# A change to a kernel

A Trainium2 kernel in raw Bass. Each change is traced through the code before it is run; then its result is given, and at the end why.

## The inputs

From the reference program:

~~~python
D_MODEL = 1024
BATCH = 1
SEQ = 256
DEPTH = 2
MIX_WIDTH = D_MODEL
RWKV_WIDTH = MIX_WIDTH // 2
HEAD_SIZE = 64
RWKV_HEADS = RWKV_WIDTH // HEAD_SIZE
DECAY_LORA = 64
AAA_LORA = 64
MV_LORA = 32
GATE_LORA = 128
RWKV_COLS = 3 * RWKV_WIDTH + DECAY_LORA + AAA_LORA + GATE_LORA
POOL_WIDTH = MIX_WIDTH - RWKV_WIDTH
POOL_WINDOWS = (2, 4, 8, 16)
POOL_GROUP = POOL_WIDTH // len(POOL_WINDOWS)
IN_COLS = RWKV_COLS + POOL_WIDTH
GN_EPS = 64e-5
NORM_EPS = 1e-6
N_KEYS = 128
N_EXPERTS = N_KEYS * N_KEYS
PEER_HEADS = 8
PEER_QDIM = 256
PEER_HALF = PEER_QDIM // 2
PEER_TOPK = 16
TOK_BLOCK = 128
N_A_LAYERS = DEPTH // 2
N_B_LAYERS = DEPTH - N_A_LAYERS
D_RNN = D_MODEL
LRU_HEADS = 4
LRU_BLOCK = D_RNN // LRU_HEADS
CONV_WIDTH = 4
LRU_C = 8.0
MLA_HEADS = 16
QK_NOPE = 64
QK_ROPE = 32
V_HEAD = 64
Q_LORA = 384
KV_LORA = 256
ROPE_THETA = 10000.0
Q_BLOCK = 128
ATTN_SCALE = 1.0 / math.sqrt(QK_NOPE + QK_ROPE)
N_EXPERTS_2 = N_KEYS * N_KEYS
PEER_HALF_2 = PEER_QDIM // 2
def setup_inputs(seed=0):
    out = dict(first_inputs(seed))
    for name, value in second_inputs(seed + 1).items():
        if name != "x":
            out[name + "_2"] = value
    return out
def setup_inputs(seed=0):
    import zlib
    import numpy as np
    out = dict(_drawn_inputs(seed))
    spreads = {}
    factors = {'ln1_g': 4.77,
     'w_up': 5.05,
     'a0': 3.014,
     'a_up': 3.254,
     'vres_down': 5.455,
     'vres_mu': 6.845,
     'vres_v0': 5.183,
     'vres_up': 5.301,
     'k_k': 43.416,
     'k_a': 4.692,
     'r_k': 3.383,
     'lnx_g': 23.485,
     'lnx_b': 21.514,
     'pool_scale': 5.471,
     'ln2_g': 3.833,
     'lnf_g': 3.636,
     'norm_mix_g_2': 2.712,
     'norm_ffn_g_2': 3.09,
     'lru_ba_2': 8.0,
     'lru_bx_2': 5.598,
     'kv_ada_b_2': 5.929,
     'kv_norm_g_2': 8.0,
     'mla_kv_latent_g_2': 7.328,
     'mla_q_latent_g_2': 8.0,
     'final_g_2': 7.761}
    for name, (base, spread) in spreads.items():
        noise = np.random.default_rng([zlib.crc32(name.encode()), seed]).standard_normal(out[name].shape)
        drawn = base * np.exp(spread * noise) if base else spread * noise
        out[name] = __import__('jax').numpy.asarray(drawn.astype(out[name].dtype))
    for name, factor in factors.items():
        out[name] = (out[name] * factor).astype(out[name].dtype)
    return out
~~~

## The kernel

This version passes the check below. Parts that the changes do not touch are left out, as marked.

~~~python
from contextlib import ExitStack, contextmanager
import numpy as np
import concourse.bass as bass
from concourse import mybir
F32 = mybir.dt.float32
F32R = mybir.dt.float32r
U32 = mybir.dt.uint32
I32 = mybir.dt.int32
ALU = mybir.AluOpType
ACT = mybir.ActivationFunctionType
AX = mybir.AxisListType
P = 128
T = 256
D = 1024
DC = D // P
TT = T // P
RW = 512
G4 = RW // P
CH = 64
NCH = T // CH
HEADS = 8
TOPK = 16
KEYS = 128
EXPERTS = KEYS * KEYS
GN_EPS = 64e-5
EPS = 1e-6
DECAY = float(np.exp(-0.5))
WINDOWS = (2, 4, 8, 16)
# ... lines 29 to 58 left out
SEGS = {}
# ... lines 60 to 63 left out
def _plan():
    n = w = 0
    for l in range(4):
        mix = [[("in0", 18), ("out0", 8)], [("in1", 19), ("out1", 8)],
# ... lines 68 to 84 left out
TAKEN = {}
_e = 0
for _name in SEGS:
    TAKEN[_name] = _e
# ... lines 89 to 98 left out
AT_TAIL, IN_NORM = 2, [0, 2, 2, 4]
FOLDS_BEFORE = [0, 0, 48, 96, 160]
# ... lines 101 to 103 left out
SMALL = {"mix0": 64, "mix1": 128, "mix2": 144, "mix3": 176}
NORMS_BEFORE = {"out0": 1, "out1": 3, "lout": 6, "wo": 8}
HSPLIT = {"ffn0": 3, "ffn1": 6, "ffn2": 9, "ffn3": 13, "wo": 11}
EB = 4
POOL_FROM, POOL_TO = 2, 4
# ... lines 109 to 115 stand in the diff
              "Z0", "X1", "XT1", "Z1", "X2", "XT2", "Gm", "Z2", "X3", "XT3", "Z3", "X4", "XT4", "Z4", "XT5",
              "XA", "U0", "RpT", "Q", "W", "Y"):
    PRODUCTS += [(_name, 0), (_name, 1)]
BY_ACT = ("At", "Bt", "Kt", "Vt", "Gm", "XA", "U0")
NTH = {p: n for n, p in enumerate(PRODUCTS)}
# ... lines 121 to 141 left out
class Seen:
    def __init__(self, eng, chain):
        self.eng, self.chain_sem, self.base, self.here = eng, chain, {}, None
    def __call__(self, sem, k=1):
# ... lines 146 to 148 left out
        else:
# ... lines 150 to 152 left out
            self.eng.wait_ge(sem, at if i is None else i * per[sem.name] + at)
# ... lines 154 to 158 left out
    def link(self, ins, sem=None):
        sem = sem or self.chain_sem
        ins.then_inc(sem, 1)
        self(sem)
# ... lines 163 to 173 left out
def build(nc, x_in_dram, w_tiles, u_tiles, v_tiles, params, consts, lora, lru_w, mla_w, mla_uv, keys_t, pool_inv,
          positions, out):
    with ExitStack() as ctx:
        def sb(name, shape, dt=F32):
            return ctx.enter_context(nc.sbuf_tensor(name, shape, dt))
        def sem(name):
            return ctx.enter_context(nc.semaphore(name))
        arena = sb("arena", [P, KEYS * T])
# ... lines 182 to 185 left out
        h_hi = sb("h_hi", [P, DC, T], F32R)
        h_lo = sb("h_lo", [P, DC, T], F32R)
        par = sb("par", [P, NPAR])
        cst = sb("cst", [P, 4, P])
# ... lines 190 to 197 left out
        ps = ctx.enter_context(nc.psum_tensor("ps", [P, 8, 512], F32))
        row_sums = lambda bank: ps[:, bank:bank + 3:2, 0:1].rearrange("p t one -> p (t one)")
        rinv_all = ps[:, 2, 0:T]
        ident, ones, head_ones, iota = (cst[:, k, :] for k in range(4))
        def pcol(name):
            a, n = PCOLS[name]
            return par[:, a:a + n]
# ... lines 205 to 228 left out
        rk = carve([("A", quad), ("B", quad), ("zp", (4, T + 16)), ("rw", (15, T)), ("late", (3, D)), ("dec", quad),
                    ("d1", quad), ("Pinv", quad), ("Pprev", quad), ("kk", quad), ("kp", quad), ("tmp", quad),
                    ("Pc", quad), ("a", quad), ("gate", quad), ("K", quad), ("R", quad), ("bonus", quad), ("y", quad),
                    ("lora", (20, P)), ("masks", (NCONST, CH)), ("pa", (4, T + 16)), ("pb", (4, T + 16)),
                    ("inv", quad), ("omu", (16,)), ("hn", (3, 2 * HEADS))])
        wide = carve([("w", (DC, T))])["w"]
# ... lines 235 to 259 left out
        choice = [("s2", (P,)), ("cand", (HEADS, 256)), ("c2", (256,)), ("eq", (HEADS // 2, TOPK, TOPK)),
                  ("val", (16, TOPK)), ("idx", (16, TOPK)), ("idf", (16, TOPK)), ("cs", (HEADS, TOPK)),
                  ("ci", (HEADS, TOPK)), ("hat", (2, HEADS, TOPK)), ("hatu", (2, HEADS, TOPK)),
                  ("e", (3, HEADS, TOPK)), ("den", (2, HEADS))]
        TK_SLOT = (KEYS - -(-sum(int(np.prod(shape)) for _, shape in choice) // T)) // EB * EB
        SC_SLOT = TK_SLOT - TT * 16 * P // T
        assert SC_SLOT > STEPS + PAIRS + 2 and TK_SLOT > LATE > SC_SLOT + 2 and (LATE + 1) % EB == 0 and KEYS - LATE == GROUPS + 1
        tk = carve([("w", (DC, T)), ("keys", (16, P)), ("q", (16, T)), ("gap", (SC_SLOT * T - 8192,)),
                    ("sc", (TT, 16, P)), *choice])
# ... lines 269 to 275 stand in the diff
        quad_buf = lambda n: rk[n].rearrange("p g t -> p (g t)")
        flat_of = lambda a: arena[:, a:a + D]
        dve_bufs = [rk["late"][:, 1, :], rk["late"][:, 2, :], flat_of(at_pa), flat_of(at_pa + 4 * (T + 16))]
        first_accs = [quad_buf("a"), quad_buf("gate"), fold_bufs[1], fold_bufs[0], acc[:, :],
# ... lines 280 to 292 left out
        def chunks_of(src, k):
            return src[:, :, k * 2 * CH:(k + 1) * 2 * CH].rearrange("p g (j t) -> p j g t", j=2)
        for k, c in enumerate(pair_at):
            c.update(A=chunks_of(rk["A"], k), B=chunks_of(rk["B"], k), K=chunks_of(rk["K"], k),
                     R=chunks_of(rk["R"], k), V=chunks_of(rk["rw"][:, 8:12, :], k))
        wa_hi, wa_lo = h_hi, h_lo
# ... lines 299 to 304 stand in the diff
        hi_done = sem("hi_done")
        lo_done = sem("lo_done")
        tile_used = sem("tile_used")
        taken = sem("taken")
        par_in = sem("par_in")
        x_in = sem("x_in")
        small_in = sem("small_in")
# ... lines 312 to 315 left out
        mid_folded = sem("mid_folded")
        late_folded = sem("late_folded")
        late0_folded = sem("late0_folded")
        row_turned = sem("row_turned")
# ... lines 320 to 325 left out
        eps_in = sem("eps_in")
# ... lines 327 to 334 left out
        h_up = sem("h_up")
        h_split = sem("h_split")
# ... lines 337 to 355 left out
        bonus_mm = sem("bonus_mm")
        bonus_out = sem("bonus_out")
        bonus_v = sem("bonus_v")
        bonus_b = sem("bonus_b")
        y_in = sem("y_in")
# ... lines 361 to 370 stand in the diff
        blk_copied = sem("blk_copied")
        state_out = sem("state_out")
        pool_ready = sem("pool_ready")
        pool_mm = sem("pool_mm")
        mix_ready = sem("mix_ready")
# ... lines 376 to 429 left out
        def _(sp):
            sp.dma_start(par[:, :], params).then_inc(par_in, 16)
            sp.dma_start(cst[:, :, :], consts[:, 0:4, :]).then_inc(par_in, 16)
# ... lines 433 to 437 left out
            for name, (first, count, source, s0) in SEGS.items():
                def load(n, j, k, i, name=name, source=source, s0=s0):
# ... lines 440 to 446 left out
                    if source == "w":
                        src = w_tiles[bass.ds(s0 + k, 1)].rearrange("a p n -> p (a n)")
                    elif source == "u":
                        src = u_tiles[bass.ds(s0 * KEYS + k, 1)].rearrange("a p n -> p (a n)")
                    else:
                        src = v_tiles[s0, :, bass.ds(k, 1), :].rearrange("p a n -> p (a n)")
                    sp.dma_start(raw[:, slot, :], src).then_inc(loaded[slot], 16)
# ... lines 454 to 457 left out
                if name == "in0":
                    for k in range(count):
                        load(first + k, first + k, IN_ORDER[0][k], None)
                        if k < 16:
                            if k >= 4:
                                sp.wait_ge(mid_folded, k - 3)
# ... lines 464 to 480 left out
            for c in range(DC):
                sp.wait_ge(fin, c + 1)
                sp.dma_start(out[:, c, :], wide[:, c, :]).then_inc(out_done, 16)
            sp.wait_ge(out_done, 16 * DC)
        @block.gpsimd
        def _(pool):
            seen = Seen(pool, chains["pool"])
            def fetch_late(l):
                first, count = ADA[l]
                pool.wait_ge(gated, T // 8 * l)
                for t in range(count):
                    if t >= 2:
                        pool.wait_ge(late_folded, FOLDS_BEFORE[l] + t - 1)
                    tile = 8 * FOLD_ORDER[l][t // 8] + t % 8
                    pool.dma_start(fold_bufs[t % 2], w_tiles[first + tile]).then_inc(ada_in[t % 2], 16)
            def middle_hots(l):
# ... lines 497 to 500 left out
                for m in range(n):
                    if m >= 2:
                        pool.wait_ge(gates_t, n * l + m - 1)
                    for q in range(POOL_FROM, POOL_TO):
                        t = 8 * m + q
# ... lines 506 to 511 stand in the diff
                        pool.wait_ge(arena_free, DC)
                    else:
                        pool.wait_ge(x_new, DC * l)
                    pool.wait_ge(row_turned, TURNED[l - 1] + IN_NORM[l])
                else:
                    pool.wait_ge(folded, FIRST - 2)
                if l < 2:
                    pool.dma_start(rk["lora"], lora[l]).then_inc(small_in, 16)
                    for h in (0, CH):
# ... lines 521 to 526 stand in the diff
                    pool.dma_start(ml["posi"].bitcast(I32), positions[0:1, :].broadcast_to([P, T])).then_inc(pos_in, 16)
                    for tt in range(TT):
                        pool.dma_start(ml["posqi"][:, tt:tt + 1].bitcast(I32),
                                       positions[0:1, tt * P:(tt + 1) * P].rearrange("a p -> p a")).then_inc(pos_in, 16)
                    a = ml_at("uq")
                    pool.dma_start(arena[:, a:a + 64 * P].rearrange("p (m k) -> p m k", k=P), mla_w).then_inc(small_in, 16)
                    pool.dma_start(ml["uv"], mla_uv).then_inc(small_in, 16)
                pool.wait_ge(h_split, DC * HSPLIT[f"ffn{l}"])
# ... lines 535 to 539 left out
        def _(act):
# ... lines 541 to 548 left out
            def ahead(name):
                first = SEGS[name][0]
                upper(first, first, None, name)
                upper(first + 1, first + 1, None, name)
            def uppers_and_squares(name, then):
                first, count = SEGS[name][:2]
                for k in range(2, count):
                    upper(first + k, first + k, None, name)
                    if k >= 3:
                        act.wait_ge(taken, TAKEN[name] + k - 2)
                        square_of(k - 3)
                upper(first + count, first + count, None, then)
                for c in range(count - 3, count):
                    act.wait_ge(taken, TAKEN[name] + c + 1)
                    square_of(c)
            def project(name, take_out, then=None):
                first, count = SEGS[name][:2]
                def step(n, j, k, i):
                    upper(n, j, i, name)
                    take_out(k, j % 2).then_inc(taken, 1)
                tiles_in_loops(act, first + 2, count - 2, step)
                for k in (count - 2, count - 1):
                    act.wait_ge(tile_used, first + k + 1)
                    take_out(k, (first + k) % 2).then_inc(taken, 1)
# ... lines 573 to 576 left out
            def square_of(c):
                act.activation(wide[:, c, :], x[:, c, :], ACT.Square).then_inc(squares, 1)
            def squares_from(ready, base):
                for c in range(DC):
                    act.wait_ge(ready, base + c + 1)
                    square_of(c)
            def norm(bank=2):
                seen(sumsq)
                act.activation(root_of_row, row_sums(bank), ACT.Sqrt, scale=1.0 / D, bias=eps[:, 0:1]).then_inc(root, 1)
# ... lines 586 to 593 left out
            def rwkv(l):
# ... lines 595 to 599 left out
                def beside(p):
# ... lines 601 to 603 left out
                    if p + s == 2:
                        act.wait_ge(taken, got + 2)
                        act.activation(rw[:, 13, :], rw[:, 13, :], ACT.Sigmoid).then_inc(lora_in, 1)
                    if 1 <= p <= 4:
                        g = p - 1
                        act.wait_ge(taken, got + s + p)
# ... lines 610 to 612 left out
                    if p == 3:
                        seen(lora_mm)
                        for g in range(G4):
                            ins = act.activation(rk["dec"][:, g, :], quarter(2, g), ACT.Sigmoid,
                                                 bias=pcol(f"w0{l}")[:, g:g + 1])
                        ins.then_inc(dec_out, 1)
                    elif p == 4:
                        for g in range(G4):
                            ins = act.activation(rk["a"][:, g, :], quarter(4, g), ACT.Sigmoid,
                                                 bias=pcol(f"a0{l}")[:, g:g + 1])
                        seen.link(ins, a_out)
                    elif p == 5:
                        for g in range(G4):
                            ins = act.activation(rk["kp"][:, g, :], rk["a"][:, g, :], ACT.Identity, bias=gain[:, g:g + 1],
                                                 scale=k_a[:, g:g + 1])
                        ins.then_inc(kp_in, 1)
                    elif p == 6:
                        if l:
                            seen(vres_mm)
                            for g in range(G4):
                                ins = act.activation(rk["R"][:, g, :], quarter(2, g), ACT.Sigmoid,
                                                     bias=pcol("vres_v0")[:, g:g + 1])
                            ins.then_inc(vres_out, 1)
                    elif p == 7:
                        seen(kk_mm)
                        act.activation(rk["hn"][:, 0, :], ps[:, 4, 0:2 * HEADS], ACT.Sqrt).then_inc(kk_root, 1)
                    elif p == 8:
                        seen(cum_ready)
                        act.activation(rk["Pc"], rk["A"], ACT.Exp, scale=-DECAY).then_inc(decays, 1)
# ... lines 642 to 644 left out
                    elif p == 10:
                        of = lambda b: b.rearrange("p g (c t) -> p (g c) t", t=CH)
                        act.wait_ge(decays, 3 * l + 2)
                        act.copy(of(rk["Pprev"])[:, :, 1:], of(rk["Pc"])[:, :, 0:CH - 1]).then_inc(decays, 1)
# ... lines 649 to 654 left out
                for k in range(count):
# ... lines 656 to 659 left out
                    if 14 <= m < 18:
                        act.wait_ge(taken, got + k)
                        act.copy(rk["zp"][:, m - 14, 16:], ps[:, n % 2, 0:T]).then_inc(taken, 1)
                    else:
                        m = min(m, 14)
                        act.activation(rw[:, m, :], ps[:, n % 2, 0:T], ACT.Identity, scale=rk["omu"][:, m:m + 1])\
# ... lines 666 to 672 stand in the diff
                chunks(l)
                seen(bonus_v)
                for g in range(G4):
# ... lines 676 to 691 stand in the diff
                    act.copy(pair_at[k][name], pair_bank(NTH[name, k] % 8)).then_inc(blk_copied, 1)
                for name in ("At", "Bt", "Kt", "Vt", "Gm", "XA", "U0"):
                    out_of(name, 0)
                    out_of(name, 1)
            def lru():
                first, count = SEGS["lin"][:2]
# ... lines 698 to 720 left out
                def roots_of(half):
                    seen(beta_in)
                    for c in range(4 * half, 4 * half + 4):
                        act.activation(tau[:, c, :], tau[:, c, :], ACT.Sqrt).then_inc(beta, 1)
                seen(sp_a)
                seen.link(act.activation(sp[:, 1, :], sp[:, 0, :], ACT.Exp, scale=-1.0))
                act.activation(sp[:, 1, :], sp[:, 1, :], ACT.Ln, bias=ones[:, 0:1]).then_inc(sp_b, 1)
                for k in range(count):
# ... lines 729 to 733 left out
                    act.copy(to, ps[:, n % 2, 0:T]).then_inc(taken, 1)
# ... lines 735 to 765 left out
            def attention():
                pairs = lambda v, j: v[:, 2 * j:2 * j + 2, :].rearrange("p a t -> p (a t)")
# ... lines 768 to 860 left out
            def weights(l, m):
                act.wait_ge(away_done, GROUPS * l + m + 1)
                for q in range(4):
                    t = 8 * m + 4 + q
                    ins = act.activation(hot_cols[m % 2][:, 4 + q, :], hot_cols[m % 2][:, 4 + q, :], ACT.Relu,
                                         bias=sel[:, 2, t:t + 1], scale=minus_w[:, 4 * m + q:4 * m + q + 1])
# ... lines 867 to 946 left out
        def _(dve):
            seen = Seen(dve, chains["dve"])
            link = seen.link
            tts, ts, stt, cp = dve.tensor_tensor, dve.tensor_scalar, dve.scalar_tensor_tensor, dve.tensor_copy
# ... lines 951 to 954 left out
            def ahead(name):
                first = SEGS[name][0]
                lower(first, first, name)
                lower(first + 1, first + 1, name)
# ... lines 959 to 983 left out
            def add_bias(l, groups, bank):
                bias = pcol(f"ada_b{l}")
                a, b = 8 * groups[0], 8 * groups[-1] + 8
                if a >= 48:
                    return tts(mod_kv[:, a - 48:b - 48], ps[:, bank, a:b], pcol("kv_ada_b")[:, a - 48:b - 48], ALU.add)
                return tts(mods[:, a:b], ps[:, bank, a:b], bias[:, a:b], ALU.add)
            def modulation(l, groups, bank, turned):
                dve.wait_ge(row_turned, TURNED[l - 1] + turned)
                link(add_bias(l, groups, bank), mod_ready)
# ... lines 993 to 1013 left out
            def fold_late0(count):
                for _ in range(count):
                    t = len(late0)
                    late0.append(t)
                    g, kc = divmod(t, 8)
                    place = FIRST + SEGS["in0"][1] + t
                    dve.wait_ge(loaded[place % RAW], 16 * (place // RAW + 1))
                    into, c = first_accs[4 + g], c_act[:, 0, kc:kc + 1]
                    if kc == 0:
                        link(ts(into, raw[:, place % RAW, :], c, None, ALU.mult), late0_folded)
                    else:
                        link(stt(into, raw[:, place % RAW, :], c, into, ALU.mult, ALU.add), late0_folded)
# ... lines 1026 to 1034 left out
            def fold_late(l, g, kc, i):
# ... lines 1036 to 1044 left out
                done = g * 8 + kc + 1 if i is None else i * 8 + (g * 8 + kc + 1)
# ... lines 1046 to 1080 left out
            def rwkv(l):
                rw, kk, kp, a, v = rk["rw"], rk["kk"], rk["kp"], rk["a"], rk["rw"][:, 8:12, :]
                r, k_in, tmp, d1, hn = rw[:, 0:4, :], rw[:, 4:8, :], rk["tmp"], rk["d1"], rk["hn"]
# ... lines 1084 to 1089 left out
                halves = lambda b: b.rearrange("p (b g) t -> p b (g t)", b=2)
                spread = lambda b: b.rearrange("p g t -> p (g t)").rearrange("p (a h) -> p a h", h=CH)
# ... lines 1092 to 1145 left out
                for k in range(count):
# ... lines 1147 to 1151 left out
                    if not 14 <= m < 18:
                        m = min(m, 14)
                        seen(zm_done)
                        stt(rw[:, m, 1:], ps[:, n % 2, 0:T - 1], mu[:, m:m + 1], rw[:, m, 1:], ALU.mult, ALU.add)\
                            .then_inc(taken, 1)
# ... lines 1157 to 1159 left out
                dve.wait_ge(taken, TAKEN[name] + count)
                if l == 0:
                    dve.wait_ge(row_turned, 4)
# ... lines 1163 to 1189 left out
                tts(rk["bonus"], rk["bonus"], v, ALU.mult).then_inc(bonus_v, 1)
# ... lines 1191 to 1212 left out
                def new_state(c):
                    end = rk["Pc"][:, :, c * CH + CH - 1].unsqueeze(2).broadcast_to([P, G4, CH])
                    tts(states[:, c % 2], pair_bank(NTH["W", c // 2] % 8)[:, c % 2], end, ALU.mult)\
# ... lines 1216 to 1281 stand in the diff
                got = TAKEN["lin"]
                w = lambda k, c: pcol("conv_w")[:, 8 * k + c:8 * k + c + 1]
                def conv(c):
                    dve.wait_ge(taken, got + c + 1)
                    link(ts(xc[:, c, :], rp[:, c, 0:T], w(0, c), pcol("conv_b")[:, c:c + 1], ALU.mult, ALU.add))
# ... lines 1287 to 1291 left out
                def one_less(half):
# ... lines 1293 to 1295 left out
                    stt(tau[:, some, :], lr["sq"][:, some, :], 1.0, tau[:, some, :], ALU.add, ALU.mult).then_inc(beta_in, 1)
# ... lines 1297 to 1307 left out
                tts(sp[:, 0, :], sp[:, 0, :], pcol("lam"), ALU.max).then_inc(sp_a, 1)
# ... lines 1309 to 1312 left out
                ts(sp[:, 4, :], sp[:, 2, :], 8.0, None, ALU.mult).then_inc(sp_c, 1)
# ... lines 1314 to 1332 left out
                for c in range(DC):
                    seen(gelu_out)
                    tts(wide[:, c, :], lr["gate"][:, c, :], lr["hs"][:, c, :], ALU.mult).then_inc(mix_ready, 1)
                modulation(2, [2, 3, 4, 5], 4, 6)
                split_lower()
            def attention():
                posf, ang, cos, sin, tmp = ml["posf"], ml["ang"], ml["cos"], ml["sin"], ml["tmp"]
# ... lines 1340 to 1458 left out
            def choose(l):
# ... lines 1460 to 1467 left out
                for tt in range(TT):
                    for k in range(STEPS):
                        lower(first + STEPS * tt + k, first + STEPS * tt + k, name)
                        if k < PAIRS:
                            if k % 4 == 0:
                                seen(score_out)
                            src = tk["sc"][:, tt, k, :]
# ... lines 1475 to 1513 left out
            def gates(l):
# ... lines 1515 to 1531 left out
                def gate(m):
# ... lines 1533 to 1560 left out
            def experts_out(l):
# ... lines 1562 to 1564 left out
                def lower_gated(k, s, i, j):
                    dve.wait_ge(wah, k + (1 + KEYS * l))
                    tts(by_quads(wa_lo[:, j % 4, :]), act_slot(s, i), by_quads(wa_hi[:, j % 4, :].bitcast(F32)),
                        ALU.subtract).then_inc(wal, 1)
# ... lines 1569 to 1576 left out
                else:
# ... lines 1578 to 1590 left out
                    if groups == 6:
# ... lines 1592 to 1595 left out
                        dve.wait_ge(row_turned, TURNED[l] + 1)
# ... lines 1597 to 1608 left out
                if l < 3:
                    modulation(l + 1, FOLD_ORDER[l + 1][:AT_TAIL], 1, AT_TAIL)
                for m in range(4):
                    seen(moe_t)
# ... lines 1613 to 1619 stand in the diff
                    norm(pcol("kv_g"), mod_kv[:, 8:16], mod_kv[:, 0:8], "dkv")
                    attention()
# ... lines 1622 to 1644 left out
                elif l == 3:
                    inverse_root()
                    seen(rinv_wide)
                    for c in range(DC):
                        scaled_by(wide, pcol("final_g"), c, fin)
        @block.tensor
# ... lines 1651 to 1657 stand in the diff
                    if not (TAKEN[name] == 0 and i is None and k < 2):
                        pe.wait_ge(taken, k + (TAKEN[name] - 1))
# ... lines 1660 to 1672 stand in the diff
                            ins = mm(o, lo[:, c, :], h_hi[:, c, :], start=False, stop=(c == DC - 1))
                    ins.then_inc(tile_used, 1)
                if fresh and TAKEN[name] == 0:
                    step(first, first, 0, None, True)
                    step(first + 1, first + 1, 1, None)
                    a = 2
                elif fresh:
                    step(first, first, 0, None, True)
                    a = 1
                in_loops(pe, name, a, b or count, step)
            def column_sums(src, bank, g):
                for m in range(8):
                    ins = mm(ps[:, bank, 8 * g + m:8 * g + m + 1], src[:, m * P:(m + 1) * P], ones[:, 0:1],
                             start=True, stop=True)
                ins.then_inc(row_turned, 1)
            def late_sums(l, a, b, bank):
                for turn in range(a, b):
                    column_sums(late_acc(l, turn), bank, FOLD_ORDER[l][turn])
            def row_squares(c, bank=2):
                seen(squares)
                for tt in range(TT):
                    ins = mm(ps[:, bank + 2 * tt, 0:1], wide[:, c, tt * P:(tt + 1) * P], ones[:, 0:1], start=(c == 0),
                             stop=(c == DC - 1))
                if c == DC - 1:
                    ins.then_inc(sumsq, 1)
# ... lines 1698 to 1706 stand in the diff
                    if c:
                        pe.wait_ge(squares, DC * NORMS_BEFORE[name] + c + 1)
                    for tt in range(TT):
                        ins = mm(ps[:, 2 + 2 * tt, 0:1], wide[:, c, tt * P:(tt + 1) * P], ones[:, 0:1], start=(c == 0),
# ... lines 1711 to 1713 left out
            def latent_squares(n):
                seen(lat_squares)
# ... lines 1716 to 1726 stand in the diff
                        at = tt * HEADS + 2 * g
                        ins = mm(ps[:, bank, at:at + 2], src[:, g, tt * P:(tt + 1) * P], head_ones[:, 0:P:CH],
                                 start=True, stop=True)
                return ins
            def by_head(src, bank):
# ... lines 1732 to 1739 stand in the diff
                products(name, 0, s + 2, fresh=True)
                pe.wait_ge(small_in, SMALL[f"mix{l}"])
                seen(lora_in, 2)
                for m in range(8):
                    mm(ps[:, 2 + m // 2, (m % 2) * T:(m % 2 + 1) * T], lw[:, m, :], rw[:, 12, :], start=True, stop=True)
# ... lines 1745 to 1758 left out
                by_token(rk["d1"], 4).then_inc(kk_mm, 1)
                products(name, s + 6, s + 11)
                seen(kk_inv)
                by_head(rk["y"], 4).then_inc(kk_wide, 1)
                products(name, s + 11, s + 13)
                seen(bonus_in)
                if l:
# ... lines 1766 to 1772 stand in the diff
                    pe.wait_ge(gate_out, 1)
                    for g in (2, 3):
                        column_sums(first_accs[g], 6, g)
                pe.wait_ge(taken, TAKEN[name] + SEGS[name][1])
# ... lines 1777 to 1780 left out
                def after(name, k):
                    if name in BY_ACT:
                        pe.wait_ge(blk_copied, l * len(ACT_TH) + ACT_TH[name, k])
                    else:
                        pe.wait_ge(blk_out, l * len(DVE_TH) + DVE_TH[name, k])
# ... lines 1786 to 1841 left out
                for k in both:
                    after("Gm", k)
                    product("U0", k, "XTb", "Gm")
                for k in both:
                    after("XA", k)
                    product("RpT", k, "XA", "T1T")
# ... lines 1848 to 1853 stand in the diff
                after("U0", 1)
                after("Kt", 1)
                after(*PRODUCTS[both_banks[1] - 8])
                after("Q", 1)
                for n in range(NCH):
# ... lines 1859 to 1862 left out
                    if n:
                        pe.wait_ge(state_out, l * 5 + (0, 1, 2, 4)[n])
                        new.append((c["Q"][:, j], S[n - 1]))
                        read.append((S[n - 1], c["RpT"][:, j]))
                    if n < NCH - 1:
                        of_chunk("W", k, j, new).then_inc(pe_blk, 1)
                    ins = of_chunk("Y", k, j, read)
# ... lines 1870 to 1896 stand in the diff
                    if h == 3:
                        pe.wait_ge(gates_out, 1)
                    for gate in range(2):
# ... lines 1900 to 1906 left out
                pe.wait_ge(small_in, SMALL["mix2"])
# ... lines 1908 to 2007 left out
            def peer(l):
# ... lines 2009 to 2031 left out
                def gate(m):
# ... lines 2033 to 2066 left out
                if l < 3:
                    tiles_in_loops(pe, first + 1, BELOW - 1, lambda n, j, k, i: step(n, j, k + 1, i))
                    pe.wait_ge(late_folded, FOLDS_BEFORE[l + 1] + 8)
# ... lines 2070 to 2074 left out
                if l < 3:
                    pe.wait_ge(late_folded, FOLDS_BEFORE[l + 2])
# ... lines 2077 to 2091 left out
            for l in range(4):
# ... lines 2093 to 2095 left out
                if l == 0:
                    for g in range(2):
                        pe.wait_ge(folded, 8 * g + 8)
                        column_sums(first_accs[g], 5, g)
                if l < 2:
                    rwkv(l)
                elif l == 2:
                    lru()
# ... lines 2104 to 2112 stand in the diff
                        row_squares(c)
                    spread_rows()
# ... lines 2115 to 2137 left out
def _layout(i):
# ... lines 2139 to 2162 left out
    for n, src in (("conv_b", "lru_conv_b_2"), ("ba", "lru_ba_2"), ("bx", "lru_bx_2"), ("lam", "lru_lambda_2")):
# ... lines 2164 to 2216 left out
    inv = np.stack([1.0 / np.minimum(pos, f(win)) for win in WINDOWS]).astype(f)
    inv = np.broadcast_to(inv, (P, 4, T))
# ... lines 2219 to 2233 left out
~~~

## The check

Each version is built for the chip and then run in the instruction-level simulator with its race detector on. The run must end, and the outputs must be finite and agree with the reference within bounds. A version can fail by a data race, a semaphore race, a deadlock, NaN or inf, wrong values, a read of memory that it has not written, or a refusal by the build. The simulator fills memory that was never written with NaN and refuses most reads of bytes that still belong to an earlier tile.

## Change 1, to the kernel above

~~~diff
--- before.py
+++ after.py
@@ -109,7 +109,7 @@
 GATE_BANKS = [4, 6]
 GROUPS = T // 8
 LRU_BANKS = [2, 4, 6, 2]
-POOL_BANKS = [6, 7, 2, 3]
+POOL_BANK = 4
 NCONST = 14
 PRODUCTS = []
 for _name in ("LT", "L", "L2T", "T1T", "T2T", "At", "Bt", "Kt", "Vt",
@@ -269,7 +269,7 @@
         sum_sb = carve([("gap", (24 * D,)), ("sum", (TT, D))])["sum"]
         oh1 = sb("oh1", [P, 2, 4, P])
         by_row = sb("by_row", [P, 2 * TT])
-        eps = sb("eps", [P, 1])
+        eps = sb("eps", [P, 2])
         root_of_row, rinv_of_row = by_row[:, 0:TT], by_row[:, TT:2 * TT]
         oh2 = sb("oh2", [P, 2, 4, P])
         fold_bufs = [v[:, :, :, :].rearrange("p a q k -> p (a q k)") for v in (oh1, oh2)]
@@ -299,6 +299,9 @@
         def hot_rows(l, m):
             return acc[:, :].rearrange("p (q k) -> p q k", q=8)
         hot_cols = [v[:, :, :, :].rearrange("p a q k -> p (a q) k") for v in (oh1, oh2)]
+        pa, pb = (v[:, :, :, :].rearrange("p a q k -> p (a q k)").rearrange("p (g t) -> p g t", g=G4) for v in (oh1, oh2))
+        def pooled_sums(g):
+            return ps[:, POOL_BANK + g // 2, (g % 2) * T:(g % 2 + 1) * T]
         def pair_bank(bank):
             return ps[:, bank, :].rearrange("p (j g k) -> p j g k", j=2, g=G4)
         loaded = [sem(f"loaded{k}") for k in range(RAW)]
@@ -361,10 +364,10 @@
         mean_mm = sem("mean_mm")
         var_in = sem("var_in")
         var_mm = sem("var_mm")
-        var_out = sem("var_out")
+        centred = sem("centred")
+        gate_gained = sem("gate_gained")
+        gate_bonus = sem("gate_bonus")
         var_root = sem("var_root")
-        var_inv = sem("var_inv")
-        var_wide = sem("var_wide")
         blocks_in = sem("blocks_in")
         pe_blk = sem("pe_blk")
         blk_out = sem("blk_out")
@@ -506,6 +509,30 @@
                         ins = pool.tensor_scalar(hot_cols[m % 2][:, q, :], iota, sel[:, 1, t:t + 1], sel[:, 2, t:t + 1],
                                                  ALU.is_equal, ALU.mult)
                     ins.then_inc(pooled, 1)
+            def moving_averages(l):
+                zp, inv = rk["zp"], rk["inv"]
+                pool.wait_ge(taken, TAKEN[f"in{l}"] + SEGS[f"in{l}"][1])
+                pool.wait_ge(small_in, SMALL[f"mix{l}"])
+                if l == 0:
+                    pool.wait_ge(row_turned, 4)
+                else:
+                    pool.wait_ge(late_folded, FOLDS_BEFORE[l + 1])
+                for k in range(4):
+                    dst, back = (pa, pb)[k % 2], WINDOWS[k] // 2
+                    if k == 0:
+                        seen.link(pool.tensor_tensor(dst, zp[:, :, 16:], zp[:, :, 16 - back:16 + T - back], ALU.add))
+                    else:
+                        src = (pb, pa)[k % 2]
+                        pool.tensor_copy(dst[:, k:, 0:back], src[:, k:, 0:back])
+                        seen.link(pool.tensor_tensor(dst[:, k:, back:], src[:, k:, back:], src[:, k:, 0:T - back], ALU.add))
+                for a, b in enumerate((pa, pb)):
+                    ins = pool.tensor_tensor(b[:, a::2, :], b[:, a::2, :], inv[:, a::2, :], ALU.mult)
+                seen.link(ins)
+                for a, b in enumerate((pa, pb)):
+                    ins = pool.tensor_tensor(b[:, a::2, :], b[:, a::2, :], zp[:, a::2, 16:], ALU.subtract)
+                ins.then_inc(pool_ready, 1)
+                seen(bonus_b)
+                pool.tensor_tensor(rk["bonus"], rk["bonus"], rk["gate"], ALU.mult).then_inc(gate_bonus, 1)
             for l in range(4):
                 if l:
                     if l == 2:
@@ -521,6 +548,7 @@
                         pool.dma_start(rk["masks"][h:h + CH], consts[h:h + CH, 0:NCONST, h:h + CH])\
                             .then_inc(small_in, 16)
                     pool.dma_start(rk["inv"], pool_inv).then_inc(small_in, 16)
+                    moving_averages(l)
                 elif l == 2:
                     pool.dma_start(lr["wts"], lru_w).then_inc(small_in, 16)
                 else:
@@ -666,7 +694,7 @@
                             .then_inc(zm_done, 1)
                     beside(k - s)
                 pairs = lambda b: b.rearrange("p (b g) t -> p b (g t)", b=2)
-                seen(bonus_mm)
+                seen(bonus_mm, 2)
                 act.copy(pairs(rk["bonus"]), ps[:, 2:4, :]).then_inc(bonus_out, 1)
                 if not l:
                     act.copy(v_first[:, :, :], rw[:, 8:12, :])
@@ -676,16 +704,27 @@
                     ins = act.activation(rk["bonus"][:, g, :], rk["bonus"][:, g, :], ACT.Identity,
                                          bias=pcol(f"lnx_b{l}")[:, g:g + 1])
                 ins.then_inc(bonus_b, 1)
+                act.preload_act_table(ACT.Sqrt)
                 ahead(f"out{l}")
-                seen(var_out)
-                act.activation(rk["hn"][:, 1, :], rk["hn"][:, 0, :], ACT.Sqrt).then_inc(var_root, 1)
+                seen(gate_bonus)
+                for g in range(G4):
+                    ins = act.activation(rk["gate"][:, g, :], rk["gate"][:, g, :], ACT.Identity,
+                                         scale=pcol(f"lnx_g{l}")[:, g:g + 1])
+                ins.then_inc(gate_gained, 1)
+                seen(pool_mm)
+                for g in range(G4):
+                    act.activation(h_hi[:, 4 + g, :], pooled_sums(g), ACT.Identity,
+                                   scale=pcol(f"pool_scale{l}")[:, g:g + 1]).then_inc(h_up, 1)
+                for b in range(2):
+                    seen(centred)
+                    act.activation(pairs(rk["tmp"])[:, b], pairs(rk["y"])[:, b], ACT.Square).then_inc(var_in, 1)
+                for b in range(2):
+                    seen(var_mm)
+                    act.activation(pairs(rk["tmp"])[:, b], ps[:, 2 + b, :], ACT.Sqrt, scale=1.0 / 64, bias=eps[:, 1:2])\
+                        .then_inc(var_root, 1)
                 for c in range(G4):
                     seen(mix_ready)
                     act.copy(h_hi[:, c, :], wide[:, c, :]).then_inc(h_up, 1)
-                seen(pool_mm)
-                for g in range(G4):
-                    act.activation(h_hi[:, 4 + g, :], ps[:, POOL_BANKS[g], 0:T], ACT.Identity,
-                                   scale=pcol(f"pool_scale{l}")[:, g:g + 1]).then_inc(h_up, 1)
             def chunks(l):
                 def out_of(name, k):
                     act.wait_ge(pe_blk, l * PAIR_STEPS + NTH[name, k] + 1)
@@ -1216,66 +1255,50 @@
                         .then_inc(state_out, 1)
                 def read_out(k):
                     cp(chunks_of(rk["y"], k), pair_bank(NTH["Y", k] % 8)).then_inc(state_out, 1)
-                fold_late0(3 if l == 0 else 0)
+                y, bonus = halves(rk["y"]), halves(rk["bonus"])
                 sums = l * PAIR_STEPS + NTH["W", 0]
+                fold_late0(1 if l == 0 else 0)
                 dve.wait_ge(pe_blk, sums + 1)
                 new_state(0)
+                fold_late0(1 if l == 0 else 0)
                 dve.wait_ge(pe_blk, sums + 2)
                 new_state(1)
+                fold_late0(1 if l == 0 else 0)
                 dve.wait_ge(pe_blk, sums + 3)
                 read_out(0)
                 dve.wait_ge(pe_blk, sums + 4)
                 new_state(2)
+                ahead(f"out{l}")
                 dve.wait_ge(pe_blk, sums + 5)
                 read_out(1)
-                y, pa, pb, zp, inv = rk["y"], rk["pa"], rk["pb"], rk["zp"], rk["inv"]
-                def window(k):
-                    dst, back = (pa, pb)[k % 2], WINDOWS[k] // 2
-                    src = zp if k == 0 else (pb, pa)[k % 2]
-                    link(tts(dst[:, k:, 16:], src[:, k:, 16:], src[:, k:, 16 - back:16 + T - back], ALU.add))
-                ahead(f"out{l}")
-                dve.memset(pa[:, :, 0:16], 0.0)
-                link(dve.memset(pb[:, :, 0:16], 0.0))
-                window(0)
-                seen(mean_mm)
-                link(stt(halves(y), ps[:, 2:4, :], -1.0 / 64, halves(y), ALU.mult, ALU.add))
-                tts(tmp, y, y, ALU.mult).then_inc(var_in, 1)
-                window(1)
-                seen(var_mm)
-                ts(hn[:, 0, :], ps[:, 0, 0:2 * HEADS], 1.0 / 64, GN_EPS, ALU.mult, ALU.add).then_inc(var_out, 1)
-                window(2)
-                seen(var_root)
-                link(dve.reciprocal(hn[:, 2, :], hn[:, 1, :]))
-                cp(spread(d1), hn[:, 2, :].unsqueeze(2).broadcast_to([P, 2 * HEADS, CH])).then_inc(var_inv, 1)
-                window(3)
-                for b in (pa, pb):
-                    a = 0 if b is pa else 1
-                    ins = tts(b[:, a::2, 16:], b[:, a::2, 16:], inv[:, a::2, :], ALU.mult)
+                for b in range(2):
+                    seen(mean_mm)
+                    stt(y[:, b], ps[:, 2 + b, :], -1.0 / 64, y[:, b], ALU.mult, ALU.add).then_inc(centred, 1)
+                for g in range(G4):
+                    if g % 2 == 0:
+                        seen(h_up, 2)
+                    stt(h_lo[:, 4 + g, :], pooled_sums(g), pcol(f"pool_scale{l}")[:, g:g + 1],
+                        h_hi[:, 4 + g, :].bitcast(F32), ALU.mult, ALU.subtract).then_inc(h_split, 1)
+                seen(gate_gained)
+                for b in range(2):
+                    seen(var_in)
+                    ins = tts(y[:, b], y[:, b], halves(rk["gate"])[:, b], ALU.mult)
                 link(ins)
-                for b in (pa, pb):
-                    a = 0 if b is pa else 1
-                    ins = tts(b[:, a::2, 16:], b[:, a::2, 16:], zp[:, a::2, 16:], ALU.subtract)
-                ins.then_inc(pool_ready, 1)
-                seen(var_wide)
-                link(tts(halves(y), halves(y), ps[:, 4:6, :], ALU.mult))
-                seen(bonus_b)
-                for g in range(G4):
-                    ins = stt(y[:, g, :], y[:, g, :], pcol(f"lnx_g{l}")[:, g:g + 1], rk["bonus"][:, g, :], ALU.mult, ALU.add)
-                link(ins)
-                if l == 0:
-                    dve.wait_ge(row_turned, 6)
-                    add_bias(0, [4, 5], 1)
-                else:
-                    modulation(1, [2, 3, 4, 5], 1, 6)
-                for g in range(G4):
-                    tts(wide[:, g, :], y[:, g, :], rk["gate"][:, g, :], ALU.mult).then_inc(mix_ready, 1)
+                seen(gate_bonus)
+                for b in range(2):
+                    seen(var_root)
+                    link(dve.reciprocal(halves(tmp)[:, b], halves(tmp)[:, b]))
+                    link(tts(y[:, b], y[:, b], halves(tmp)[:, b], ALU.mult))
+                    for g in (2 * b, 2 * b + 1):
+                        tts(wide[:, g, :], rk["y"][:, g, :], rk["bonus"][:, g, :], ALU.add).then_inc(mix_ready, 1)
                 for c in range(G4):
                     seen(h_up)
                     tts(h_lo[:, c, :], wide[:, c, :], h_hi[:, c, :].bitcast(F32), ALU.subtract).then_inc(h_split, 1)
-                for g in range(G4):
-                    seen(h_up)
-                    stt(h_lo[:, 4 + g, :], ps[:, POOL_BANKS[g], 0:T], pcol(f"pool_scale{l}")[:, g:g + 1],
-                        h_hi[:, 4 + g, :].bitcast(F32), ALU.mult, ALU.subtract).then_inc(h_split, 1)
+                if l == 0:
+                    dve.wait_ge(row_turned, 6)
+                    add_bias(0, [4, 5], 6)
+                else:
+                    modulation(1, [2, 3, 4, 5], 6, 6)
             def lru():
                 rp, xc, ig, tau, sp = (lr[n] for n in ("rp", "xc", "ig", "tau", "sp"))
                 first, count = SEGS["lin"][:2]
@@ -1613,7 +1636,8 @@
                     for c in range(2):
                         stt(x[:, 2 * m + c, :], ps[:, [6, 7, 0, 1][m], c * T:(c + 1) * T], g2[:, 2 * m + c:2 * m + c + 1],
                                   x[:, 2 * m + c, :], ALU.mult, ALU.add).then_inc(x_new, 1)
-            dve.memset(eps[:, :], EPS).then_inc(eps_in, 1)
+            dve.memset(eps[:, 1:2], GN_EPS)
+            dve.memset(eps[:, 0:1], EPS).then_inc(eps_in, 1)
             dve.wait_ge(par_in, 32)
             for l in range(4):
                 if l == 3:
@@ -1651,7 +1675,7 @@
         def _(pe):
             seen = Seen(pe, None)
             mm = pe.matmul
-            def products(name, a=0, b=None, fresh=False):
+            def products(name, a=0, b=None, fresh=False, chunks=range(DC), midway=None):
                 first, count = SEGS[name][:2]
                 def step(n, j, k, i, fresh=False):
                     pe.wait_ge(lo_done if fresh else hi_done, n + 1)
@@ -1660,13 +1684,15 @@
                     o = ps[:, j % 2, 0:T]
                     hi = t_hi[:, j % SPL, :].rearrange("p (c m) -> p c m", c=DC)
                     lo = t_lo[:, j % SPL, :].rearrange("p (c m) -> p c m", c=DC)
-                    for c in range(DC):
+                    for m, c in enumerate(chunks):
                         if fresh:
+                            if midway and m == DC // 2:
+                                midway()
                             seen(h_split)
-                        mm(o, hi[:, c, :], h_hi[:, c, :], start=(c == 0), stop=False)
+                        mm(o, hi[:, c, :], h_hi[:, c, :], start=(m == 0), stop=False)
                         mm(o, hi[:, c, :], h_lo[:, c, :], start=False, stop=False)
                         if fresh:
-                            ins = mm(o, lo[:, c, :], h_hi[:, c, :], start=False, stop=(c == DC - 1))
+                            ins = mm(o, lo[:, c, :], h_hi[:, c, :], start=False, stop=(m == DC - 1))
                     if not fresh:
                         pe.wait_ge(lo_done, n + 1)
                         for c in range(DC):
@@ -1698,9 +1724,11 @@
             def spread_rows():
                 seen(rinv_rows)
                 for tt in range(TT):
-                    ins = mm(ps[:, 2, tt * P:(tt + 1) * P], rinv_of_row[:, tt:tt + 1].broadcast_to([P, P]), ident,
-                             start=True, stop=True)
+                    ins = pe.transpose(ps[:, 2, tt * P:(tt + 1) * P], rinv_of_row[:, tt:tt + 1].broadcast_to([P, P]), ident)
                 ins.then_inc(rinv_wide, 1)
+            def keep_clock(n, bank):
+                for _ in range(n):
+                    mm(ps[:, bank, 0:T], ident, cst[:, 0:2, :].rearrange("p a k -> p (a k)"), start=True, stop=True)
             def squares_of_out(name):
                 seen(squares_added)
                 for c in (0, 6, 7):
@@ -1716,11 +1744,12 @@
                 for c in range(n):
                     ins = mm(ps[:, 2, 0:T], ones, ml["sq"][:, c, :], start=(c == 0), stop=(c == n - 1))
                 ins.then_inc(lat_sums, 1)
-            def head_sum(src, bank):
+            def head_sum(src, bank, done, ready=None):
                 for b in range(2):
-                    ins = mm(ps[:, bank + b, :], head_ones, src[:, 2 * b:2 * b + 2, :].rearrange("p g t -> p (g t)"),
-                             start=True, stop=True)
-                return ins
+                    if ready:
+                        seen(ready)
+                    mm(ps[:, bank + b, :], head_ones, src[:, 2 * b:2 * b + 2, :].rearrange("p g t -> p (g t)"),
+                       start=True, stop=True).then_inc(done, 1)
             def by_token(src, bank):
                 for g in range(G4):
                     for tt in range(TT):
@@ -1732,8 +1761,8 @@
                 wide_of = src.rearrange("p g t -> p (g t)").rearrange("p (a c) -> p a c", c=P)
                 for g in range(G4):
                     for tt in range(TT):
-                        ins = mm(ps[:, bank + g // 2, (g % 2) * T + tt * P:(g % 2) * T + (tt + 1) * P],
-                                 wide_of[:, tt * G4 + g, :], ident, start=True, stop=True)
+                        ins = pe.transpose(ps[:, bank + g // 2, (g % 2) * T + tt * P:(g % 2) * T + (tt + 1) * P],
+                                           wide_of[:, tt * G4 + g, :], ident)
                 return ins
             def rwkv(l):
                 rw, lw, name, s = rk["rw"], rk["lora"], f"in{l}", 2 + l
@@ -1766,7 +1795,7 @@
                     pe.wait_ge(vres_out, 1)
                 else:
                     pe.wait_ge(dec_out, 1)
-                head_sum(rk["tmp"], 2).then_inc(bonus_mm, 1)
+                head_sum(rk["tmp"], 2, bonus_mm)
                 products(name, s + 13)
                 if l == 0:
                     pe.wait_ge(mid_folded, 16)
@@ -1848,6 +1877,12 @@
                 for k in both:
                     after("Bt", k)
                     product("Q", k, "XA", "Bt")
+                after("RpT", 1)
+                seen(pool_ready)
+                for g in range(G4):
+                    src = pa if g % 2 == 0 else pb
+                    ins = mm(pooled_sums(g), lw[:, 16 + g, :], src[:, g, :], start=True, stop=True)
+                ins.then_inc(pool_mm, 1)
                 S = [states[:, c % 2] for c in range(3)]
                 both_banks = NTH["W", 0], NTH["Y", 1]
                 after(*PRODUCTS[both_banks[0] - 8])
@@ -1870,27 +1905,15 @@
                     if j:
                         ins.then_inc(pe_blk, 1)
                 pe.wait_ge(state_out, l * 5 + 5)
-                head_sum(rk["y"], 2).then_inc(mean_mm, 1)
+                head_sum(rk["y"], 2, mean_mm)
+                head_sum(rk["tmp"], 2, var_mm, var_in)
+            def sums_between(l):
                 if l == 0:
                     pe.wait_ge(late0_folded, 16)
-                    column_sums(first_accs[4], 1, 4)
+                    column_sums(first_accs[4], 6, 4)
+                    column_sums(first_accs[5], 6, 5)
                 else:
-                    late_sums(1, AT_TAIL, 4, 1)
-                seen(var_in)
-                by_token(rk["tmp"], 0).then_inc(var_mm, 1)
-                if l == 0:
-                    column_sums(first_accs[5], 1, 5)
-                else:
-                    late_sums(1, 4, 5, 1)
-                seen(var_inv)
-                by_head(rk["d1"], 4).then_inc(var_wide, 1)
-                if l:
-                    late_sums(1, 5, 6, 1)
-                seen(pool_ready)
-                for g in range(G4):
-                    src = rk["pa"] if g % 2 == 0 else rk["pb"]
-                    ins = mm(ps[:, POOL_BANKS[g], 0:T], lw[:, 16 + g, :], src[:, g, 16:], start=True, stop=True)
-                ins.then_inc(pool_mm, 1)
+                    late_sums(1, AT_TAIL, 6, 6)
             def lru():
                 def head_gates(h):
                     seen(xc_ready, 2)
@@ -2104,9 +2127,14 @@
                 else:
                     attention()
                 name = ("out0", "out1", "lout", "wo")[l]
-                products(name, fresh=True)
+                if l < 2:
+                    products(name, fresh=True, chunks=(4, 5, 6, 7, 0, 1, 2, 3), midway=lambda: sums_between(l))
+                else:
+                    products(name, fresh=True)
                 squares_of_out(name)
+                keep_clock(1, 7)
                 spread_rows()
+                keep_clock(3, 7)
                 peer(l)
                 if l % 2:
                     for c in range(DC):
~~~

### Trace

1. Hunks in order.
- Constants: `POOL_BANK = 4` replaces four banks. `eps` becomes [P, 2]. `pa`, `pb` become views of `oh1`, `oh2`, and `pooled_sums(g)` covers banks 4 and 5.
- Semaphores: `centred`, `gate_gained`, `gate_bonus` come in; `var_out`, `var_inv`, `var_wide` go.
- Pool: `moving_averages(l)` forms windows and `bonus*gate`.
- ACT: `seen(bonus_mm, 2)`, a table preload, gate scaling, pooled halves of `h_hi`, Square and Sqrt on `tmp`.
- DVE: split folds, centring by halves, new tail order, bias sums from bank 6, second eps memset.
- PE: `products` gets `chunks` and `midway`; transposes in `spread_rows` and `by_head`; `keep_clock` in bank 7; `head_sum` signals per half; pool matmuls precede W; `sums_between`.

2. Shapes and space. `oh1` is [P,2,4,128], 1024 floats, split as g=4, t=256. `eps` grows by 4 bytes per partition. The carved `rk["pa"]`, `rk["pb"]` stay in place, so no arena offset moves.

3. Do the windows come out right without the 16 zero columns? k=0 gives `pa` = zp[t]+zp[t-1], using column 15 of zp as before. k=1 (back 2) copies `pa[:,1:,0:2]` to `pb`, then adds from column 2. k=2 writes `pa[:,2:]` from `pb[:,2:]`, back 4. k=3 writes `pb[:,3:]` from `pa[:,3:]`, back 8. Below `back` the shifted term was zero, so the copy is exact. Groups 0,2 end in `pa`, 1,3 in `pb`, as the PE line `pa if g % 2 == 0 else pb` expects. Multiplication by inv and subtraction of zp follow by the same parity.

4. The Pool `tensor_copy` carries no increment; can the next step read it stale? It touches columns 0:back and the linked add touches the rest. The Trainium skill's GPSIMD page warns that cores are not ordered with each other, but each core starts an instruction after its own share of the preceding one. The add's completion needs all eight cores, so `seen.link` covers the copy. The first multiply and subtract of each pair are covered by the second in the same way.

5. Who last owned `oh1`, `oh2`? At l=0 they are `first_accs[2]` and `[3]`, turned by `column_sums(first_accs[g], 6, g)`; the Pool waits for `row_turned` 4, which PE issues for g=0..3 before the chunk products. At l=1 they are DMA landing buffers, and the wait is `late_folded` 48 = FOLDS_BEFORE[2], all folds of layer 1. Later writers in `peer` follow PE's read through `pool_mm` and the out projection. Inputs: `small_in` 64 equals four DMAs at l=0, 128 eight by l=1, and the DMAs are issued before the wait. zp is covered by `taken` at TAKEN+count, the threshold that DVE also uses.

6. Can that new Pool position deadlock? PE waits `pool_ready` before W. The Pool needs the in projection, `row_turned` 4 and the folds, all issued earlier on other queues. `bonus_b` is needed only after `pool_ready`; ACT produces it after `chunks(l)`, whose products precede the pool matmul. No cycle.

7. Banks of the pool matmuls. Counting PRODUCTS: XA is 48,49; U0 50,51; RpT 52,53; Q 54,55; W 56,57; Y 58,59. RpT used banks 4,5; W and Y use 0..3. `after("RpT", 1)` waits for DVE's copy of the last RpT, and the in-order queue puts (RpT,0) first if its copy is issued first; the issuing DVE lines are left out. Each bank holds two groups, each one start+stop matmul over disjoint columns, so cleared bits harm nothing.

8. Do ACT and DVE collide in banks 4 and 5? ACT reads g=0,1 from bank 4 and then 2,3 from bank 5. DVE does `seen(h_up, 2)` at g=0, so ACT has left bank 4; at g=2 another two, so it has left bank 5. No overlap. Eight `h_up` are produced and 2+2+4 consumed. `h_hi[:, 4:8]` is now written while W and Y run. The in projection's reads of it are over by `pool_mm`; the placement of `states` is left out.

9. Banks 2 and 3. PE waits `state_out` l*5+5; DVE still makes five increments. `head_sum(y)` signals per half, and DVE centres half b from bank 2+b after its own signal. PE's variance matmul b waits `var_in`, which follows `centred`, so bank 2+b has been read. ACT reads bank 2 while PE writes bank 3: different banks. `tmp` half b is overwritten by Sqrt only after `var_mm`. `bonus_mm` now counts two per layer and ACT takes two.

10. Is `y` overwritten during Square? DVE takes `seen(var_in)` for each half before multiplying by gate. Gate: the Pool reads it, ACT scales it after `gate_bonus`, and DVE reads after `gate_gained`. The result is (y-mean)*gate*lnx_g/sqrt(var+eps) + (bonus+lnx_b)*gate, equal to the old product. The sum is scaled by 1/64 and `eps[:, 1:2]` holds GN_EPS; its memset precedes the signalled one on the same queue, DVE being strict FIFO.

11. Tail liveness. ACT's order is pool `h_up`, two Squares, two Sqrts, then copies of `wide`. DVE's order is centre, pooled `h_lo`, multiply, normalise, lower. PE does mean, variance, then the first out step in order 4..7, midway, 0..3. Midway at l=0 needs `late0_folded` 16; three folds are still issued, one at a time. DVE issues every `h_split` before it waits `row_turned` 6, so PE and DVE do not wait on each other. At l=1 `late_sums(1, 2, 6, 6)` gives four increments, reaching the +6 of `modulation`.

12. Midway with an open group: the accumulation is in bank 0 or 1, column sums in bank 6. Q's evacuation was awaited by `after("Q", 1)`, which is for 55 in bank 7; (Q,0) in bank 6, whose copy PE uses as an operand in chunk 0, lies behind `state_out` as well. `start=(m == 0)` and `stop=(m == DC - 1)` match the permuted order; later steps start at chunk 4 and stop in the lo loop. The accumulator buffers are read later than before; the new writes between (`tmp`, `y`, `wide`, gate, bonus) go to buffers already live in the layer.

13. The bias add of groups 4 and 5 at l=0 is unlinked. It writes `mods[:, 32:48]`, used in the feed-forward norm after many linked DVE steps. It closes.

14. Transposes. out = in.T @ identity with fp32 input and output gives out[m,n] = rinv[n], the same as the matmul. The TensorE page allows this mode into PSUM. `keep_clock` writes bank 7 with start+stop from constants; its first call follows `seen(squares_added)`. Readers of bank 7 in attention are left out, but the output projection consumes the results of ACT's copies from it.

15. Weighing. No fault is established. The riskiest new access is the Pool's write over `oh1`/`oh2`, closed by `row_turned` 4 and `late_folded` 48; next is the shared read of banks 4 and 5, closed by `seen(h_up, 2)`. Remaining doubt lies in left-out buffer placements and bank 7 readers. The forecast is a pass.

Verdict before the run: it passes the check (chance of passing: 79 in 100).

### Result

The version passed the check. It also gave the right result on a Trainium2 chip.

## Why change 1 passed

A near version failed with a data race:

~~~text
RaceCondition: Single-core race (core 0)
WRITE(arena) without proper synchronization with prior op READ(arena) which is Pool instruction #13, but this WRITE is only synchronized with Pool instructions through #4.
Prior Instruction I-1067 :  PL TensorTensor wait:S[chain_pool]>=2 out=[dt.float32@arena_set+29216:[[32768, 128], [272, 3], [1, 256]]] in=[dt.float32@arena_set+28128:[[32768, 128], [272, 3], [1, 256]], dt.float32@arena_set+28126:[[32768, 128], [272, 3], [1, 256]]] op=AluOpType.add  update:S[chain_pool]++1
[cut]
~~~

From that version to this one (the hunks that bear on the fault; 2 others are left out):

~~~diff
--- before.py
+++ after.py
@@ -300,4 +300,5 @@
             return acc[:, :].rearrange("p (q k) -> p q k", q=8)
         hot_cols = [v[:, :, :, :].rearrange("p a q k -> p (a q) k") for v in (oh1, oh2)]
+        pa, pb = (v[:, :, :, :].rearrange("p a q k -> p (a q k)").rearrange("p (g t) -> p g t", g=G4) for v in (oh1, oh2))
         def pooled_sums(g):
             return ps[:, POOL_BANK + g // 2, (g % 2) * T:(g % 2 + 1) * T]
@@ -510,21 +511,24 @@
                     ins.then_inc(pooled, 1)
             def moving_averages(l):
-                pa, pb, zp, inv = rk["pa"], rk["pb"], rk["zp"], rk["inv"]
+                zp, inv = rk["zp"], rk["inv"]
                 pool.wait_ge(taken, TAKEN[f"in{l}"] + SEGS[f"in{l}"][1])
                 pool.wait_ge(small_in, SMALL[f"mix{l}"])
                 if l == 0:
-                    pool.wait_ge(mid_folded, 16)
-                pool.memset(pa[:, :, 0:16], 0.0)
-                seen.link(pool.memset(pb[:, :, 0:16], 0.0))
+                    pool.wait_ge(row_turned, 4)
+                else:
+                    pool.wait_ge(late_folded, FOLDS_BEFORE[l + 1])
                 for k in range(4):
                     dst, back = (pa, pb)[k % 2], WINDOWS[k] // 2
-                    src = zp if k == 0 else (pb, pa)[k % 2]
-                    seen.link(pool.tensor_tensor(dst[:, k:, 16:], src[:, k:, 16:], src[:, k:, 16 - back:16 + T - back],
-                                                 ALU.add))
+                    if k == 0:
+                        seen.link(pool.tensor_tensor(dst, zp[:, :, 16:], zp[:, :, 16 - back:16 + T - back], ALU.add))
+                    else:
+                        src = (pb, pa)[k % 2]
+                        pool.tensor_copy(dst[:, k:, 0:back], src[:, k:, 0:back])
+                        seen.link(pool.tensor_tensor(dst[:, k:, back:], src[:, k:, back:], src[:, k:, 0:T - back], ALU.add))
                 for a, b in enumerate((pa, pb)):
-                    ins = pool.tensor_tensor(b[:, a::2, 16:], b[:, a::2, 16:], inv[:, a::2, :], ALU.mult)
+                    ins = pool.tensor_tensor(b[:, a::2, :], b[:, a::2, :], inv[:, a::2, :], ALU.mult)
                 seen.link(ins)
                 for a, b in enumerate((pa, pb)):
-                    ins = pool.tensor_tensor(b[:, a::2, 16:], b[:, a::2, 16:], zp[:, a::2, 16:], ALU.subtract)
+                    ins = pool.tensor_tensor(b[:, a::2, :], b[:, a::2, :], zp[:, a::2, 16:], ALU.subtract)
                 ins.then_inc(pool_ready, 1)
                 seen(bonus_b)
@@ -1271,5 +1276,6 @@
                     stt(y[:, b], ps[:, 2 + b, :], -1.0 / 64, y[:, b], ALU.mult, ALU.add).then_inc(centred, 1)
                 for g in range(G4):
-                    seen(h_up)
+                    if g % 2 == 0:
+                        seen(h_up, 2)
                     stt(h_lo[:, 4 + g, :], pooled_sums(g), pcol(f"pool_scale{l}")[:, g:g + 1],
                         h_hi[:, 4 + g, :].bitcast(F32), ALU.mult, ALU.subtract).then_inc(h_split, 1)
@@ -1875,6 +1881,6 @@
                 seen(pool_ready)
                 for g in range(G4):
-                    src = rk["pa"] if g % 2 == 0 else rk["pb"]
-                    ins = mm(pooled_sums(g), lw[:, 16 + g, :], src[:, g, 16:], start=True, stop=True)
+                    src = pa if g % 2 == 0 else pb
+                    ins = mm(pooled_sums(g), lw[:, 16 + g, :], src[:, g, :], start=True, stop=True)
                 ins.then_inc(pool_mm, 1)
                 S = [states[:, c % 2] for c in range(3)]
~~~

The place that could break most easily is the scratch for the window sums, once they move from DVE to Pool. The near version kept it in `rk["pa"]` and `rk["pb"]`, in the arena. Its message names a Pool add that reads 28128 and 28126 and writes 29216, three groups of 256. With 288 elements of offset (272+16), the bases are 27840 and 28928, 1088 apart. So this is trip k=1, `pa` into `pb`.

A later arena write was ordered with Pool only through #4, while this read is #13. The message is cut before the writer. Likely it is an ACT copy into `pair_at` (Gm or XA), whose blocks, placed in left-out lines, cover the same bytes. In the old kernel DVE did the window sums itself, after `dve.wait_ge(pe_blk, sums + 5)`, when PE was done with those blocks.

This version defines `pa, pb` over `(oh1, oh2)`, outside the arena. Their earlier users are covered by `pool.wait_ge(row_turned, 4)`, after PE has summed `first_accs[2]` and `[3]`, and by `pool.wait_ge(late_folded, FOLDS_BEFORE[l + 1])`, which is 48 at l=1. `pool_ready` then orders PE's read.

The deciding rule comes from the message: a write needs a wait that covers the other engine's earlier read.

The trace in hindsight. The forecast was right. Step 5 decided it: it asked who owned `oh1` and `oh2` and found both waits. One detail is false: step 12 puts the first use of (Q,0) in chunk 0, but the line that appends `c["Q"][:, j]` stands under `if n:`, so it is first used at n=1; PE's waits `after("Q", 1)` and `state_out` still cover the evacuation of bank 6 before the column sums there, so the verdict does not change. Step 2 noted only that `rk["pa"]` and `rk["pb"]` stay in place and missed that blocks of `pair_at` share their bytes, which is why the move mattered. Steps 7, 8, 12 and 14 rested on left-out lines: the issue order of the RpT copies, the placement of `states`, other accumulator placements, and bank 7 readers. Steps 10 and 13 leaned on queue order and on unprinted linked DVE steps. The simulator pass settles these for its race detector, and the chip run gave right values once. Step 8 also closed a real risk: the near version took one `h_up` before reading bank 4, which ACT could still be reading; that pair was not named by its message.

To carry over. When scratch work moves from one engine to another, list every other name that covers the same bytes, such as a flat view from the same offset, and check that its later writes wait for the new engine's reads.
